# A change to a kernel

A Trainium2 kernel in Tile. Each change is traced through the code before it is run; then its result is given, and at the end why.

## The inputs

From the reference program:

~~~python
D_MODEL = 1024
BATCH = 1
SEQ = 256
DEPTH = 1
N_MIXERS = 2
N_ATTN_LAYERS = (DEPTH + N_MIXERS - 1) // N_MIXERS
N_FOURIER_LAYERS = DEPTH // N_MIXERS
N_DIFF_HEADS = 8
DIFF_HEAD_DIM = D_MODEL // N_DIFF_HEADS // 2
DIFF_V_DIM = 2 * DIFF_HEAD_DIM
Q_BLOCK = 128
N_FOURIER_GROUPS = 4
FOURIER_GROUP_DIM = D_MODEL // N_FOURIER_GROUPS
N_EXPERT_GROUPS = 4
EXPERTS_PER_GROUP = 4
N_EXPERTS = N_EXPERT_GROUPS * EXPERTS_PER_GROUP
EXPERT_TOP_K = 2
D_EXPERT = D_MODEL // 2
N_ADA = 6
ADA_INIT_SCALE = 0.5
EPS = 1e-6
N_ATTN_HEADS = 8
ATTN_HEAD_DIM = 64
KV_LATENT = 256
N_IDX_HEADS = 8
IDX_HEAD_DIM = 32
TOPK_MAX = 256
N_RWKV_HEADS = 8
RWKV_HEAD_DIM = 64
DECAY_LORA = 64
AAA_LORA = 64
GATE_LORA = 160
N_GROUPS = 4
EXPERTS_PER_GROUP_2 = 8
N_EXPERTS_2 = N_GROUPS * EXPERTS_PER_GROUP_2
D_EXPERT_2 = 512
TOP_K_EXPERTS = 2
NORM_EPS = 1e-6
GN_EPS = 64e-5
ATTN_W = N_ATTN_HEADS * ATTN_HEAD_DIM
RWKV_W = N_RWKV_HEADS * RWKV_HEAD_DIM
IDX_Q_W = N_IDX_HEADS * IDX_HEAD_DIM
def setup_inputs(seed=0):
    out = dict(first_inputs(seed))
    for name, value in second_inputs(seed + 1).items():
        if name != "x":
            out[name + "_2"] = value
    return out
def setup_inputs(seed=0):
    import zlib
    import numpy as np
    out = dict(_drawn_inputs(seed))
    spreads = {}
    factors = {'norm_mix': 6.666,
     'norm_ffn': 4.158,
     'attn_lam_q1': 3.155,
     'attn_lam_k1': 102.712,
     'attn_lam_q2': 6.639,
     'attn_lam_k2': 8.0,
     'attn_subln': 4.716,
     'router_group_b': 8.0,
     'router_expert_b': 7.964,
     'mix_norm_g_2': 4.313,
     'kv_norm_g_2': 28.621,
     'q_norm_g_2': 30.375,
     'k_norm_g_2': 32.938,
     'rwkv_w2_2': 5.41,
     'rwkv_a0_2': 7.459,
     'rwkv_k_k_2': 200.0,
     'rwkv_k_a_2': 8.0,
     'rwkv_ln_w_2': 200.0,
     'rwkv_ln_b_2': 197.439,
     'moe_norm_g_2': 14.388,
     'router_expert_bias_2': 32.474,
     'rwkv_w0_2': 2.686}
    for name, (base, spread) in spreads.items():
        noise = np.random.default_rng([zlib.crc32(name.encode()), seed]).standard_normal(out[name].shape)
        drawn = base * np.exp(spread * noise) if base else spread * noise
        out[name] = __import__('jax').numpy.asarray(drawn.astype(out[name].dtype))
    for name, factor in factors.items():
        out[name] = (out[name] * factor).astype(out[name].dtype)
    return out
~~~

## The kernel

This version passes the check below. Parts that the changes do not touch are left out, as marked.

~~~python
import contextlib
import math
import concourse.bass as bass
import concourse.tile as tile
from concourse import mybir
from concourse.masks import make_identity
F32 = mybir.dt.float32
F32R = mybir.dt.float32r
I32 = mybir.dt.int32
AF = mybir.ActivationFunctionType
ALU = mybir.AluOpType
AX = mybir.AxisListType
PSUM = bass.MemoryType.PSUM
P = 128
D = 1024
S = 256
# ... lines 17 to 23 stand in the diff
def fl(ap):
    return ap.rearrange("p a s -> p (a s)")
PLAN = ("m idx kv l qa0 k0 qa1 k1 r0 r1 v0 v1 ga0 ga1 ga2 ga3 gr0 gr1 gr2 gr3 wba0 wba1 wbr0 wbr1 wob0 "
        "wob1 wob2 wob3")
class Ctx:
    pass
class Units:
    def __init__(self, pool, n):
# ... lines 32 to 40 left out
    def get(self, dt=F32):
        t = self.raw()
        v = t.rearrange("p (k s) -> p k s", s=S)
        return (v if dt == F32 else v.bitcast(dt)), t
class Halves:
# ... lines 46 to 48 left out
    def get(self, s=S):
        if not self.list:
            t = self.units.raw()
            self.list += [(t, 0), (t, 1)]
        t, i = self.list.pop(0)
        v = t[:, 1024 * i:1024 * i + 1024].rearrange("p (k s) -> p k s", s=s)
        self.names[id(v)] = t, i, v
        return v
    def free(self, *vs):
        for v in vs:
            t, i, _ = self.names.pop(id(v))
            for e in self.list:
                if e[0] is t:
                    self.list.remove(e)
                    self.units.give(t)
                    break
            else:
                self.list.append((t, i))
    def close(self):
        assert not self.names and not self.list
class Stream:
# ... lines 70 to 72 left out
    def size(self, n, newest=False):
        while len(self.slots) > n:
            self.units.give(self.slots.pop(-1 if newest else 0))
        self.slots[:0] = [self.units.raw() for _ in range(n - len(self.slots))]
    def grow(self):
        self.slots += [self.units.raw() for _ in range(len(self.units.list))]
# ... lines 79 to 81 left out
    def get(self, name):
        return self.asked.pop(name) if name in self.asked else self.load(name)
    def load(self, name):
        src, k = self.items.pop(name)
        t = self.slots.pop(0)
        self.slots.append(t)
        v = t[:, :src.shape[1]]
        self.nc.sync.dma_start(v, src)
        return v.rearrange("p (k n) -> p k n", k=k)
def run(gen):
    for _ in gen:
        pass
def weave(*gens, fill=None, ratio=0.0, waits=0.0):
    live = [[0.0, i, g, w] for i, (g, w) in enumerate(gens)]
# ... lines 96 to 119 left out
def setup(c, tp):
    nc, cp = c.nc, c.const
    V, G = nc.vector, nc.gpsimd
    c.ident = cp.tile([P, P], F32, name="ident")
    make_identity(nc, c.ident)
    c.ones = cp.tile([P, P], F32, name="ones")
    V.memset(c.ones, 1.0)
    c.c32 = cp.tile([P, 1], F32, name="c32")
    V.memset(c.c32, 1.0 / 32)
    c.o32 = cp.tile([P, P], F32, name="o32")
    V.memset(c.o32, 1.0 / 32)
    c.iota = cp.tile([P, P], F32, name="iota")
    c.iota32 = cp.tile([P, P], F32, name="iota32")
# ... lines 133 to 137 left out
    c.sel = cp.tile([P, 2, 32], F32, name="sel")
    for a in range(2):
        V.tensor_tensor(c.sel[:, a], c.ident[:, 64 * a:64 * a + 32], c.ident[:, 64 * a + 32:64 * a + 64], ALU.add)
    c.tri = cp.tile([P, P], F32, name="tri")
    G.memset(c.tri, 1.0)
    G.affine_select(out=c.tri, in_=c.tri, pattern=[[1, P]], compare_op=ALU.is_gt,
                    fill=0.0, base=0, channel_multiplier=-1)
    c.rev = cp.tile([P, 32], F32, name="rev")
    ri = tp.tile([P, 32], I32, name="rev_i")
    G.iota(ri, pattern=[[-1, 32]], base=64, channel_multiplier=0)
    V.tensor_copy(c.rev, ri)
    di = tp.tile([P, 2, S], I32, name="di")
    G.iota(di, pattern=[[P, 2], [-1, S]], base=0, channel_multiplier=1)
    c.negD = cp.tile([P, 2, S], F32, name="negD")
    V.tensor_copy(c.negD, di)
    V.scalar_tensor_tensor(out=c.negD, in0=c.negD, scalar=-1.0, in1=c.negD, op0=ALU.mult, op1=ALU.min)
# ... lines 154 to 157 left out
def load_late(c, tp):
    nc, cp, I = c.nc, c.const, c.I
    lm = tp.tile([P, 4, 64], F32, name="lm")
    for i, nm in enumerate(["attn_lam_q1", "attn_lam_q2", "attn_lam_k1", "attn_lam_k2"]):
# ... lines 162 to 165 left out
    nc.vector.tensor_reduce(ls, lp, AX.X, ALU.add)
    nc.scalar.activation(ls, ls, AF.Exp)
    c.lam = cp.tile([P, 1], F32, name="lam")
# ... lines 169 to 171 left out
    c.subg = cp.tile([P, 1], F32, name="subg")
    nc.vector.tensor_scalar(c.subg, c.col["subln"], 1.0 - lam_init, None, ALU.mult)
def late_pools(c):
    c.const2 = c.stack.enter_context(c.tc.tile_pool(name="const2", bufs=1))
def load_router1(c):
    nc, cp, I = c.nc, c.const2, c.I
    c.rw1 = cp.tile([P, KD, 20], F32, name="rw1")
    nc.scalar.dma_start(c.rw1.rearrange("p k n -> p (k n)"), I["router1"])
    c.rb1 = cp.tile([P, 20], F32, name="rb1")
    nc.scalar.dma_start(c.rb1, I["router1_b"].partition_broadcast(P))
def masks2(c):
    nc, I = c.nc, c.I
    V, G = nc.vector, nc.gpsimd
# ... lines 185 to 196 left out
    nf = c.col["norm_final"].unsqueeze(2).to_broadcast([P, KD, 16])
    V.tensor_tensor(c.nfw[:, :, 16:32], nf, nf, ALU.mult)
    c.nfsel, ni = c.unf[:, 256:258], c.unf[:, 258:259].bitcast(I32)
    G.iota(ni, pattern=[[0, 1]], base=0, channel_multiplier=1)
# ... lines 201 to 203 left out
    c.zr = [new(2, P) for _ in range(3)]
# ... lines 205 to 213 left out
    i4 = c.ident.rearrange("p (g m) -> p g m", g=4)
    for h in range(2):
        V.tensor_copy(c.hb2[:, :, h], i4[:, :, h:h + 1].to_broadcast([P, 4, 64]))
    c.mlt = new(2, 64)
    G.memset(c.mlt, 1.0)
    for h in range(2):
        for i, op in ((0, ALU.is_gt), (1, ALU.is_ge)):
            G.affine_select(out=c.mlt[H2[h], i], in_=c.mlt[H2[h], i], pattern=[[1, 64]], compare_op=op,
                            fill=0.0, base=0, channel_multiplier=-1)
    c.lev = new(6, 64)
    pi, ti, a, b = (fl(c.zr[0])[:, 64 * i:64 * i + 64].bitcast(I32) for i in range(4))
    G.iota(pi, pattern=[[0, 64]], base=0, channel_multiplier=1)
    G.iota(ti, pattern=[[1, 64]], base=0, channel_multiplier=0)
    V.tensor_scalar(pi, pi, 63, None, ALU.bitwise_and)
    def level(dst, si, ti, l):
        V.tensor_scalar(a, si, l, 1, ALU.logical_shift_right, ALU.bitwise_or)
        V.tensor_scalar(b, ti, l, None, ALU.logical_shift_right)
        V.tensor_tensor(dst, a, b, ALU.is_equal)
        V.tensor_scalar(a, si, l, None, ALU.logical_shift_right)
        V.tensor_tensor(a, a, b, ALU.is_equal)
        V.tensor_tensor(dst, dst, a, ALU.subtract)
        V.tensor_scalar(dst, dst, 0.0, None, ALU.max)
    for l in range(6):
        level(c.lev[:, l], ti, pi, l)
    c.nlev = new(2, 64)
    V.tensor_scalar(c.nlev[:, 0], c.lev[:, 0], -1.0, None, ALU.mult)
# ... lines 240 to 243 left out
    c.eye = c.const2.tile([P, 64], F32, name="eye")
    V.tensor_tensor(c.eye, c.ident[:, 0:64], c.ident[:, 64:128], ALU.add)
# ... lines 246 to 249 left out
    for r in range(4):
        G.tensor_copy(c.rep[32:64, 32 * r:32 * r + 32], c.ident[32:64, 32:64])
    c.cm = new(2, S)
    G.memset(c.cm, 0.0)
    G.affine_select(out=c.cm, in_=c.cm, pattern=[[P, 2], [-1, S]], compare_op=ALU.is_ge,
                    fill=NEG, base=0, channel_multiplier=1)
# ... lines 256 to 262 left out
def setup2(c):
    nc, cp, I = c.nc, c.const2, c.I
    V, G = nc.vector, nc.gpsimd
# ... lines 266 to 304 left out
    ps = bank(c)
# ... lines 306 to 309 left out
    row = c.small.tile([P, 512], F32, name="mvsum", bufs=1)
# ... lines 311 to 315 left out
        row = matvec_rows(c, cond, [c.st.get(nm + "a"), c.st.get(nm + "b")])
# ... lines 317 to 326 left out
    V = nc.vector
# ... lines 328 to 333 left out
    for (_, f), eng in zip(jobs, engs):
# ... lines 335 to 377 left out
        ps = bank(c)
        for i, row in enumerate(rows):
# ... lines 380 to 389 left out
    V = c.nc.vector
    V.tensor_scalar(y.bitcast(I32), v.bitcast(I32), -0.5, float(0x5f3759df), ALU.mult, ALU.add)
    for _ in range(3):
        V.tensor_tensor(z, y, y, ALU.mult)
        V.scalar_tensor_tensor(out=z, in0=z, scalar=-0.5, in1=v, op0=ALU.mult, op1=ALU.mult)
        V.scalar_tensor_tensor(out=y, in0=z, scalar=1.5, in1=y, op0=ALU.add, op1=ALU.mult)
def token_sum(c, sq, kn, pool, w=None, sel=None):
    nc = c.nc
    ps = bank(c)
# ... lines 399 to 421 left out
    ps = bank(c)
# ... lines 423 to 439 left out
def modulated(c, src, rs, A, B, pool, out=None, hi=None, lo=None, ks=range(KD), each=None):
# ... lines 441 to 463 left out
        self.c, self.plan, self.free = c, plan, free
        self.tiles, self.users = {}, {}
# ... lines 466 to 485 left out
    def get(self, name):
        assert self.plan[self.taken][0] == name, (name, self.plan[self.taken])
        self.taken += 1
        self.prepare(self.taken - self.done)
        w = self.tiles.pop(name)
        self.prepare(1)
        return w
# ... lines 493 to 499 left out
        if any(f is u for f in self.free):
# ... lines 501 to 508 left out
def fm3(c, ps, w, c0, n, x, kn=KD):
# ... lines 510 to 514 left out
def fm3g(c, ps, w, c0, n, x, kn=KD):
# ... lines 516 to 521 left out
def fm(c, ps, w, c0, n, x, kn=KD):
# ... lines 523 to 526 left out
    V, A, T = nc.vector, nc.scalar, nc.tensor
    yield -2.0
    ps = bank(c)
# ... lines 530 to 558 left out
    V, A = c.nc.vector, c.nc.scalar
# ... lines 560 to 567 left out
    T = c.nc.tensor
    ps = [pool.tile([P, 512], F32, name=f"e{i}") for i in range(6)]
# ... lines 570 to 586 left out
def attention1(c, x, o, qkv, ap, sps, pop):
    nc, st = c.nc, c.st
    V, A, G, T = nc.vector, nc.scalar, nc.gpsimd, nc.tensor
# ... lines 590 to 653 left out
    def norm(po, al):
        ss = ap.tile([P, 4], F32, name="oss", bufs=2)
        on = ap.tile([P, 4, P], F32, name="on", bufs=2)
        p4 = po.rearrange("p t j d -> p (t j) d")
# ... lines 658 to 669 left out
        A.activation(oh, pt, AF.Copy, scale=c.subg)
        V.scalar_tensor_tensor(out=ol, in0=pt, scalar=c.subg, in1=oh.bitcast(F32), op0=ALU.mult, op1=ALU.subtract)
# ... lines 672 to 699 left out
        self.c, self.x, self.name, self.ps = c, x, name, ps
# ... lines 701 to 737 left out
        c, T = self.c, self.c.nc.tensor
# ... lines 739 to 755 left out
        c, V = self.c, self.c.nc.vector
# ... lines 757 to 780 left out
    ps = bank(c)
# ... lines 782 to 787 left out
        self.c, self.ps, self.rb, self.G, self.E, self.first, self.cap = c, ps, rb, G, E, first, cap
        self.pool = pool
        self.NE = NE = G * E
        T = self.T
# ... lines 792 to 801 left out
        V = self.c.nc.vector
# ... lines 803 to 810 left out
        c, nc, T, G, E, NE = self.c, self.c.nc, self.T, self.G, self.E, self.NE
        V = nc.vector
# ... lines 813 to 831 left out
        A = self.A = T([P, 2, NE], "A")
# ... lines 833 to 845 left out
        nc, T = self.c.nc, self.T
# ... lines 847 to 853 left out
        c, nc, NE, A = self.c, self.c.nc, self.NE, self.A
# ... lines 855 to 865 left out
        nc, T, NE, gs = self.c.nc, self.T, self.NE, self.gs
        V = nc.vector
# ... lines 868 to 877 left out
def dispatch(c, ep, tok, slot, e0, n, cap, xe, low=None):
# ... lines 879 to 887 left out
    per = 512 // m
    nb = KD // per
    for b0 in range(0, nb, 4):
        bs = [(kp, bank(c)) for kp in range(b0, min(b0 + 4, nb))]
        for i, h in enumerate(tok):
            for kp, ps in bs:
# ... lines 894 to 898 left out
                for jj in range(per) if i else ():
                    k = per * kp + jj
                    o, src = xe[:, k], ps[:, jj * m:(jj + 1) * m]
# ... lines 902 to 906 left out
def hidden(c, ep, pg, cap):
# ... lines 908 to 917 left out
    p4 = pt[:, :4 * w].rearrange("p (f a s) -> p f a s", f=4, a=2)
# ... lines 919 to 939 left out
def gated(c, ep, py, gc, gt, qs=(0, 1)):
# ... lines 941 to 967 left out
def load_gain(c, ap, pool):
    gt = pool.tile([P, 512], F32, name="gt")
    for q in range(2):
        c.nc.scalar.dma_start(gt[H2[q]], ap[5 * D + 512 * q:5 * D + 512 * (q + 1)].partition_broadcast(64))
    return gt
def to_features(c, acc):
    def add(yy, PT, stop=False, qs=(0, 1)):
        for q in qs:
            for b in range(4):
                fb = 4 * q + b
                c.nc.tensor.matmul(acc[:, fb // 2, (fb % 2) * S:(fb % 2 + 1) * S], yy[:, q, b * P:(b + 1) * P], PT,
                                   start=False, stop=stop, skip_group_check=True)
    return add
def to_rows(c, acc):
    def add(yy, PT, stop=False, qs=(0, 1)):
        for q in qs:
            for t in range(2):
                c.nc.tensor.matmul(acc[:, 2 * t + q], PT[:, t * P:(t + 1) * P], yy[:, q],
                                   start=False, stop=stop, skip_group_check=True)
    return add
def experts(c, pfx, NE, tok, slot, gate, add, cap, ep, gt, at={}, end=lambda q: None):
# ... lines 989 to 994 left out
        py = bank(c)
# ... lines 996 to 1020 left out
        w, py = st.get(f"{pfx}d{e}q{q}"), bank(c)
# ... lines 1022 to 1055 left out
def block1(c, xT):
    nc, tc, st, I = c.nc, c.tc, c.st, c.I
# ... lines 1058 to 1060 left out
    def mv(*parts, hs=(0, 1)):
        for i in parts:
            for h in hs:
                o = slice(8 * i + 4 * h, 8 * i + 4 * h + 4)
# ... lines 1065 to 1070 left out
    his = [un.raw() for _ in range(6)]
    c.sp = Splits(c, [(f"win{w}{q}{h}", "vg") for h in "ab" for w in range(3) for q in range(2)],
                  [(u[:, :1024], u[:, 1024:]) for u in his])
    with tc.tile_pool(name="n1", bufs=1) as np_, tc.tile_pool(name="pe1", bufs=1, space=PSUM) as pe1:
# ... lines 1075 to 1080 left out
        def ready(h):
            o = slice(4 * h, 4 * h + 4)
# ... lines 1083 to 1096 left out
    sums = [usum[:, 512 * i:512 * i + 512] for i in range(4)]
# ... lines 1098 to 1104 left out
    with tc.tile_pool(name="px1", bufs=1, space=PSUM) as px:
        c.banks.append((pl, 1))
        with tc.tile_pool(name="at", bufs=1) as ap, tc.tile_pool(name="sps", bufs=3, space=PSUM) as sps:
# ... lines 1108 to 1111 left out
            proj, heads, done = attention1(c, x, (oh, ol), qkv, ap, sps, banks(c, px, 1, "po"))
# ... lines 1113 to 1118 left out
            def dense():
# ... lines 1120 to 1122 left out
                c.sp.free.append((uxh, uxl))
                c.sp.prepare(1)
                st.ahead([n for n, _ in c.sp.plan if n in st.items])
# ... lines 1126 to 1143 left out
    un.give(*(t for u in c.sp.free for t in u))
    th, tl = (t.rearrange("p (t d) -> p t d", t=2).bitcast(F32R) for t in (uoh, uol))
    with contextlib.ExitStack() as stack:
# ... lines 1147 to 1157 left out
        for b in range(4):
            nc.tensor.matmul(acc[:, b], c.ident, fl(xT[:, 2 * b:2 * b + 2]), start=True, stop=False, skip_group_check=True)
        split_rows(c)
        st.grow()
        add = to_features(c, acc)
# ... lines 1163 to 1174 left out
    ps = bank(c)
    for j in range(2):
        yield from fm3g(c, ps[:, j * S:(j + 1) * S], w, j * P, P, x)
    c.sp.release(name)
    sink(ps)
def shifted(c, ps, out, mu, omu):
    c.nc.scalar.activation(out, ps, AF.Identity, scale=omu)
    c.nc.vector.scalar_tensor_tensor(out=out[:, 1:], in0=ps[:, :S - 1], scalar=mu, in1=out[:, 1:],
# ... lines 1183 to 1188 stand in the diff
        self.gl = rp.tile([P, 2, S], F32, name="gl")
    def mixed(self, x, kw):
        c, gl, col = self.c, self.gl, self.c.col
        w = c.sp.get("m")
        pm = bank(c)
        fm3(c, pm[:, :S], w, 0, P, x)
        c.sp.release("m")
# ... lines 1196 to 1198 left out
    def lora(self, x):
        c, rp, col, sl = self.c, self.rp, self.c.col, self.sl
        V, A, G, T = c.nc.vector, c.nc.scalar, c.nc.gpsimd, c.nc.tensor
# ... lines 1202 to 1209 left out
        for dst, r, b in ((lw, H2[0], col["hw0"]), (th, H2[1], col["ha0"])):
            for bp in range(2):
# ... lines 1212 to 1215 left out
                for j in range(2):
                    A.activation(dst[:, 2 * bp + j], ps[:, j * S:(j + 1) * S], AF.Tanh,
                                 bias=b[:, 2 * bp + j:2 * bp + j + 1], scale=0.5)
                yield 0.9
        sl.free(los)
# ... lines 1221 to 1223 left out
        rst = fl(c.reset)
        for b in range(4):
            V.tensor_tensor_scan(cs[:, b], rst, lw[:, b], 0.0, ALU.mult, ALU.add)
        sl.free(lw)
        self.ec, self.en = sl.get(), sl.get()
        A.activation(self.ec, cs, AF.Exp)
        A.activation(self.en, cs, AF.Exp, scale=-1.0)
        sl.free(cs)
        self.dec = rp.tile([P, 16], F32, name="dec")
        V.tensor_copy(self.dec, chunks(self.ec)[:, :, 63])
# ... lines 1234 to 1237 left out
    def project(self, x, early):
        c, rp, col, sl = self.c, self.rp, self.c.col, self.sl
        V, A, G, T = c.nc.vector, c.nc.scalar, c.nc.gpsimd, c.nc.tensor
        def lin(nm, dst, m0):
            for q in range(2):
                def sink(ps):
                    for j in range(2):
                        b = 2 * q + j
                        shifted(c, ps[:, j * S:(j + 1) * S], dst[:, b], col["mu"][:, m0 + b:m0 + b + 1],
# ... lines 1247 to 1256 left out
        sl.free(sq)
        kk, th = sl.get(), self.th
        for i in range(2):
            ps = bank(c)
            for j in range(2):
                T.matmul(ps[:, j * S:(j + 1) * S], fl(c.hb2[:, 2 * i + j]), y, start=True, stop=True)
# ... lines 1263 to 1271 left out
        sl.free(kf)
# ... lines 1273 to 1275 left out
        kkr = self.kkr = self.ukkr.rearrange("p (i a s) -> p i a s", i=16, a=2)
        V.tensor_tensor(kkr[:, :, 0, 1:64], chunks(kk)[:, :, 1:64], chunks(ec)[:, :, 0:63], ALU.mult)
        V.tensor_copy(kkr[:, :, 0, 0:1], chunks(kk)[:, :, 0:1])
        V.tensor_tensor(kkr[:, :, 1], chunks(r), chunks(ec), ALU.mult)
        sl.free(ec)
        bt, kt = sl.get(), sl.get()
        G.tensor_tensor(bt, kk, th, ALU.mult)
        sl.free(kk, th)
        V.tensor_tensor(kt, k, en, ALU.mult)
        V.tensor_tensor(bt, bt, en, ALU.mult)
        sl.free(en)
        self.bt, self.kt = bt, kt
# ... lines 1288 to 1294 left out
        for bp in range(2):
            ps = bank(c)
            T.matmul(ps, c.blk, fl(r[:, 2 * bp:2 * bp + 2]), start=True, stop=True)
            V.tensor_tensor(fl(bon[:, 2 * bp:2 * bp + 2]), ps, fl(v[:, 2 * bp:2 * bp + 2]), ALU.mult)
            yield 0.9
        sl.free(r, k)
        for b in range(4):
            G.tensor_scalar(bon[:, b], bon[:, b], col["ln_b"][:, b:b + 1], None, ALU.add)
    def products(self, pb):
        c, sl = self.c, self.sl
# ... lines 1305 to 1311 stand in the diff
        bc = lambda m, n: m.unsqueeze(1).to_broadcast([P, n, 64])
        half = lambda: pb().rearrange("p (c s) -> p c s", s=64)
        os = [slice(0, 8), slice(8, 16)]
        def prod(src, o1, o2):
            lhs = chunks(src)
# ... lines 1317 to 1341 stand in the diff
            for i in range(8):
                for r_ in H2:
                    T.matmul(ps[r_, i], kkr[r_, o.start + i, 0], chunks(self.bt)[r_, o.start + i], start=True, stop=True)
                if i == 3:
                    yield 1.1 / 2
            V.tensor_tensor(X[:, o], ps, bc(c.nlev[:, 0], 8), ALU.mult)
            V.tensor_tensor(X[:, o], X[:, o], bc(c.eye, 8), ALU.add)
# ... lines 1349 to 1365 stand in the diff
                    for r_ in H2:
                        T.matmul(ps[r_, i], self.akT[r_, o.start + i], self.vt[r_, o.start + i], start=True, stop=True)
                    if i == 3:
# ... lines 1369 to 1386 stand in the diff
                for i in range(8):
                    for r_ in H2:
                        T.matmul(pt[r_, i], Pm[r_, o.start + i], XT[r_, o.start + i], start=True, stop=True)
                    if i == 3:
                        yield 1.1 / 2
# ... lines 1392 to 1409 stand in the diff
        vt, ktt, bb, R, XT = self.vt, self.ktt, self.bb, self.R, self.XT
        half = lambda: pb().rearrange("p (c s) -> p c s", s=64)
        quarter = lambda: pb().rearrange("p (c a s) -> p c a s", c=4, a=2)
        os = [slice(0, 8), slice(8, 16)]
        UG, MQ = R, kkr
        for hp in range(4):
            ps = quarter()
            for ci in range(4):
                for r_ in H2:
                    T.matmul(fl(ps[r_, ci]), XT[r_, 4 * hp + ci], fl(R[r_, 4 * hp + ci]), start=True, stop=True)
                if ci == 1:
                    yield 0.9 / 2
            A.activation(UG[:, 4 * hp:4 * hp + 4], ps, AF.Copy, scale=-1.0)
            yield 0.9 / 2
        sl.free(XT)
# ... lines 1425 to 1454 stand in the diff
            for hp in range(4):
                for r_ in H2:
                    T.matmul(ps[r_, hp], MQ[r_, 4 * hp + ci, 0], N[r_, 4 * hp + ci - 1], start=True, stop=True)
            V.tensor_tensor(N4[:, :, ci], N4[:, :, ci], ps[:, 0:4], ALU.add)
            yield 0.65
            yield -0.85
        yT = self.yT = sl.get()
# ... lines 1462 to 1478 stand in the diff
        c, rp, col, yT, sl = self.c, self.rp, self.c.col, self.yT, self.sl
        V, A, G, T = c.nc.vector, c.nc.scalar, c.nc.gpsimd, c.nc.tensor
        sq = sl.get()
        for bp in range(2):
            ps = bank(c)
            y2 = fl(yT[:, 2 * bp:2 * bp + 2])
            T.matmul(ps, c.blk, y2, start=True, stop=True)
# ... lines 1486 to 1490 left out
        for bp in range(2):
# ... lines 1492 to 1497 left out
            A.copy(fl(g[:, 2 * bp:2 * bp + 2]), ps)
# ... lines 1499 to 1501 left out
        for i in range(2):
            ps = bank(c)
            for j in range(2):
                T.matmul(ps[:, j * S:(j + 1) * S], fl(c.hb2[:, 2 * i + j]), y, start=True, stop=True)
            y2 = fl(yT[:, 2 * i:2 * i + 2])
# ... lines 1507 to 1513 left out
        sl.free(sq, g, self.bon)
def take(gen, n):
    for _ in range(n):
        try:
            yield next(gen)
        except StopIteration:
            return
class Dsa:
    def __init__(self, c, sl, rp):
        self.c, self.sl, self.rp = c, sl, rp
# ... lines 1524 to 1526 left out
    def index(self, x):
        c, sl, rp, kw = self.c, self.sl, self.rp, self.kw
        V, A, G, T = c.nc.vector, c.nc.scalar, c.nc.gpsimd, c.nc.tensor
        qi, ki = self.idx[:, 0:2], self.idx[:, 2]
        yield from lin_block(c, "idx", x, lambda ps: A.copy(fl(qi), ps))
        ps = bank(c)
        T.matmul(ps[:, :S], c.rep[32:64], kw[32:64], start=True, stop=True)
        A.copy(ki, ps[:, :S])
        pw = bank(c)
        for t in range(2):
            T.transpose(pw[:, t * 8:t * 8 + 8], kw[64:72, t * P:(t + 1) * P], c.ident[64:72, 64:72])
        wi = rp.tile([P, 2, 8], F32, name="wi")
        V.tensor_scalar(fl(wi), pw[:, 0:16], 32 ** -0.5 * 8 ** -0.5, None, ALU.mult)
        self.wi = wi
        yield 0.5
    def topk(self):
        c, sl, rp = self.c, self.sl, self.rp
        V, A, G, T = c.nc.vector, c.nc.scalar, c.nc.gpsimd, c.nc.tensor
# ... lines 1545 to 1547 left out
        for t in range(2):
            n = (t + 1) * P
            sc, wk = fl(scs[:, 0:4])[:, t * P:t * P + n], fl(pens)[:, t * P:t * P + n]
            for hp in range(4):
                ps = bank(c)
                for j in range(2):
                    rr = slice(32 * hp, 32 * hp + 32)
                    T.matmul(ps[:, j * n:(j + 1) * n], qi[rr, j, t * P:(t + 1) * P], ki[rr, :n],
                             start=True, stop=True)
                rl = rls[:, 2 * (hp % 2):2 * (hp % 2) + 2]
                A.activation(rl[:, :, :n], ps[:, :2 * n].rearrange("p (j s) -> p j s", j=2), AF.Relu)
                for j in range(2):
                    h = hp + 4 * j
# ... lines 1561 to 1571 left out
        sl.free(rls, self.idx)
        self.scs, self.picked = scs, True
    def head_norm(self, x, g, n):
        c, sl, rp = self.c, self.sl, self.rp
        V, A, G, T = c.nc.vector, c.nc.scalar, c.nc.gpsimd, c.nc.tensor
# ... lines 1577 to 1581 left out
        sl.free(sq)
        yield -1.0
        for i in range(2):
            ps = bank(c)
            for j in range(2):
                T.matmul(ps[:, j * S:(j + 1) * S], fl(c.hb2[:, 2 * i + j]), y, start=True, stop=True)
# ... lines 1588 to 1592 left out
    def qkv(self, x):
        c, sl, rp = self.c, self.sl, self.rp
        V, A, G, T = c.nc.vector, c.nc.scalar, c.nc.gpsimd, c.nc.tensor
        kvs = sl.get()
        kv, sq = kvs[:, 0:2], kvs[:, 2:4]
        yield from lin_block(c, "kv", x, lambda ps: V.tensor_copy(fl(kv), ps))
# ... lines 1599 to 1603 left out
        for q in range(2):
            yield from lin_block(c, f"qa{q}", x, lambda ps: A.copy(fl(qT[:, 2 * q:2 * q + 2]), ps))
# ... lines 1606 to 1617 left out
        for bp in range(2):
# ... lines 1619 to 1621 left out
            A.copy(fl(kT[:, 2 * bp:2 * bp + 2]), ps)
# ... lines 1623 to 1629 left out
        sl.free(kvs)
        own.size(0)
        yield from self.head_norm(kT, c.col["kg"], 1)
    def heads(self, pb):
        c, sl, rp = self.c, self.sl, self.rp
        V, A, G, T = c.nc.vector, c.nc.scalar, c.nc.gpsimd, c.nc.tensor
# ... lines 1636 to 1639 left out
        three = [sl.get(512) for _ in range(2)]
        pen = fl(self.pens)
        def scores(h):
            rr, hp = H2[h % 2], h // 2
            ps = pb()
            sc = three[0][:, h % 2]
            mx = rp.tile([P, 4], F32, name="dmx", bufs=2)
            for t in range(2):
                n = (t + 1) * P
                o = slice(t * P, t * P + n)
                T.matmul(ps[:, o], qT[rr, hp, t * P:(t + 1) * P], kT[rr, hp, :n], start=True, stop=True)
                V.tensor_tensor_reduce(out=sc[:, o], in0=ps[:, o], in1=pen[:, o], scale=-2.0 ** -(h + 1), scalar=3.0e38,
                                       op0=ALU.add, op1=ALU.min, accum_out=mx[:, t:t + 1])
            for t in range(2):
                o = slice(t * P, t * P + (t + 1) * P)
                A.activation(sc[:, o], sc[:, o], AF.Exp, bias=mx[:, t:t + 1], scale=-1.0, accum_out=mx[:, 2 + t:3 + t])
            V.reciprocal(mx[:, 2:4], mx[:, 2:4])
            for t in range(2):
                o = slice(t * P, t * P + (t + 1) * P)
                G.tensor_scalar(sc[:, o], sc[:, o], mx[:, 2 + t:3 + t], None, ALU.mult)
            return sc
        def rest(h, sc):
            rr, hp = H2[h % 2], h // 2
            pt = pb()
            for s in range(3):
                T.transpose(pt[:, s * P:(s + 1) * P], sc[:, s * P:(s + 1) * P], c.ident)
            pT = three[1][:, h % 2]
            A.copy(pT[:, :3 * P], pt[:, :3 * P])
            yield 0.33
            yield -1.17
            po = pb()
# ... lines 1671 to 1674 left out
            V.tensor_copy(oT[rr, hp], po[rr, :S])
# ... lines 1676 to 1685 left out
        sl.free(self.scs, qT, kT, v, *three)
# ... lines 1687 to 1694 left out
def block2(c, acc, out):
    nc, tc, st, I = c.nc, c.tc, c.st, c.I
    V, A, G, T = nc.vector, nc.scalar, nc.gpsimd, nc.tensor
# ... lines 1698 to 1700 left out
    (xh, uxh), (xl, uxl) = (un.get(F32R) for _ in range(2))
# ... lines 1702 to 1707 left out
    with tc.tile_pool(name="n2", bufs=1) as np_:
# ... lines 1709 to 1718 left out
        V.scalar_tensor_tensor(out=v[:, :, 1], in0=v[:, :, 0], scalar=EPS, in1=v[:, :, 1], op0=ALU.mult, op1=ALU.add)
# ... lines 1720 to 1729 left out
    with tc.tile_pool(name="hp2", bufs=1) as hp, tc.tile_pool(name="rp", bufs=1) as rp:
        c.sp.free += [(hp.tile([P, 2048], F32, name=f"hi{i}"), un.raw()) for i in range(2)]
        sl = Halves(un)
# ... lines 1733 to 1743 left out
        def branch(br, of):
            while br not in ready:
                yield -0.3
            src = of()
# ... lines 1748 to 1753 left out
            for q in range(2):
# ... lines 1755 to 1757 left out
                for fp in range(2):
# ... lines 1759 to 1762 left out
                    t2 = fl(th[br][:, b:b + 2])
                    V.scalar_tensor_tensor(out=t2, in0=t2, scalar=1.0, in1=ps, op0=ALU.add, op1=ALU.mult)
                    if br == "r":
                        o = slice(b, b + 2)
# ... lines 1767 to 1795 left out
        with tc.tile_pool(name="pj", bufs=2, space=PSUM) as pj, tc.tile_pool(name="pb", bufs=1, space=PSUM) as pbp:
# ... lines 1797 to 1828 left out
        un.give(*(l for _, l in c.sp.free))
    th_, tl_ = (t.rearrange("p (t d) -> p t d", t=2).bitcast(F32R) for t in (uxh, uxl))
    with stack:
# ... lines 1832 to 1843 left out
        add = to_rows(c, acc)
# ... lines 1845 to 1847 left out
        def end(q):
            for t, (copy, dma) in enumerate(((V.tensor_copy, nc.sync), (A.copy, nc.scalar))):
                f = c.xe[:, 512 * (2 * q + t):512 * (2 * q + t + 1)]
                copy(f, acc[:, 2 * t + q])
# ... lines 1852 to 1854 left out
def tiles():
    it = {}
    a = slice(None)
# ... lines 1858 to 1860 left out
    def cols(name, key, x0, n):
        for q in range(n):
            w(f"{name}{q}", key, (a, slice(x0 + 256 * q, x0 + 256 * q + 256)))
    for b, x in (("a", ""), ("b", "_2")):
        for i in range(12):
            cs = slice(512 * i, 512 * (i + 1))
            if b == "a" or i < 4:
                for h in range(2):
                    w(f"ad{b}{i}{'ab'[h]}", f"ada_w{x}", (slice(512 * h, 512 * (h + 1)), cs), k=4)
            else:
                for h in range(4):
                    w(f"ad{b}{i}{h}", f"ada_w{x}", (slice(256 * h, 256 * (h + 1)), cs), k=2)
    for p in range(3):
        for q in range(4):
            cs = slice(D * p + 256 * q, D * p + 256 * (q + 1))
            for h in range(2) if q < 2 else ():
                w(f"win{p}{q}{'ab'[h]}", "attn_w_in", (slice(512 * h, 512 * (h + 1)), cs), k=4)
# ... lines 1878 to 1881 left out
    w("m", i, (a, slice(2856, 2888)), (a, slice(1024, 1120)))
    w("l", i, (a, slice(2600, 2856)))
    w("idx", i, (a, slice(768, 1024)))
    w("kv", i, (a, slice(512, 768)))
# ... lines 1886 to 1891 left out
    for q in range(2):
        cs = slice(512 * q, 512 * (q + 1))
# ... lines 1894 to 1896 left out
    for pfx, n, x in (("x", 16, ""), ("y", 32, "_2")):
        for e in range(n):
            for h in range(2):
                hs = slice(512 * h, 512 * (h + 1))
                w(f"{pfx}g{e}{h}", f"expert_w_gate{x}", (e, hs), k=4)
                w(f"{pfx}u{e}{h}", f"expert_w_up{x}", (e, hs), k=4)
                w(f"{pfx}d{e}{h}", f"expert_w_down{x}", (e, slice(256 * h, 256 * (h + 1))), k=2)
        for q in range(2):
            w(f"{pfx}d{n - 1}q{q}", f"expert_w_down{x}", (n - 1, a, slice(512 * q, 512 * (q + 1))), k=4)
# ... lines 1906 to 1915 left out
def columns(vec):
    return sum(n for _, n in vec)
# ... lines 1918 to 1927 left out
    one = {n: np.asarray(a) for n, a in inputs.items() if a.size}
    one = {n: a if n == "norm_final" else a[0] for n, a in one.items()}
# ... lines 1930 to 1948 left out
    for key, at, k in tiles().values():
# ... lines 1950 to 1954 left out
    for name, (key, at, k) in tiles().items():
# ... lines 1956 to 1962 left out
def width(key, at):
    s = at[-1]
    if isinstance(s, slice) and s.start is not None and (len(at) == 3 or not key.startswith("expert")):
        return s.stop - s.start
    return {"w_kv_up_2": 1024}.get(key, 1024 if "down" in key else 512)
def build(tc, I, out):
    c = Ctx()
    nc = tc.nc
    c.tc, c.nc, c.I = tc, nc, I
    with tc.tile_pool(name="const", bufs=1) as c.const, \
            tc.tile_pool(name="units", bufs=1) as upool, \
            tc.tile_pool(name="small", bufs=2) as c.small, \
            tc.tile_pool(name="ps", bufs=2, space=PSUM) as c.ps, contextlib.ExitStack() as c.stack:
        c.banks = [(c.ps, 2)]
        c.turn = 0
        c.un = Units(upool, NU)
        c.st = Stream(nc, weights(I), c.un)
        xT, c.uxT = c.un.get()
        c.st.size(7)
        with tc.tile_pool(name="ld", bufs=1) as lp:
            nc.sync.dma_start(c.uxT, I["x"])
            load_vectors(c)
            setup(c, lp)
        acc = block1(c, xT)
        block2(c, acc, out)
# ... lines 1988 to 1994 stand in the diff
        aps[name] = nc.dram_tensor("in_" + name, a.shape, mybir.dt.from_np(a.dtype), kind="ExternalInput").ap()
    out = nc.dram_tensor("out_0", (1, S, D), F32, kind="ExternalOutput").ap()
    with tile.TileContext(nc) as tc:
        build(tc, aps, out)
    r = run_bass_kernel_spmd(nc, [arrays], core_ids=[0])
    return r.results[0]["out_0"]
~~~

## The check

Each version is built for the chip and then run in the instruction-level simulator with its race detector on. The run must end, and the outputs must be finite and agree with the reference within bounds. A version can fail by a data race, a semaphore race, a deadlock, NaN or inf, wrong values, a read of memory that it has not written, or a refusal by the build. The simulator fills memory that was never written with NaN and refuses most reads of bytes that still belong to an earlier tile. Tile gives a tile its slot at its first write; tiles of one tag take their slots in the order in which the code first writes them, while other ready work may be reordered; a deadlock over slots is found when the kernel is built. The race detector takes semaphore waits and drains, with what follows from them, as order. Queue order serves between TensorE's matmuls and transposes, except in the row-tile case below; on another engine it does not order a compute instruction's write after an earlier compute instruction's read, whatever the distance. It also counts as data races, when nothing orders them, two engines on one PSUM bank and 32-partition quadrant, reads included; two matmuls from different row tiles of one tiling mode into one bank and quadrant; and two Pool instructions in which different Q7 cores both read or both write the same 16 partitions, the cores being counted from each operand's start partition. A wait on an engine's compute instruction covers its earlier compute instructions. Most reads of SBUF or PSUM bytes last written under another tensor's name are refused, padding included.

## Change 1, to the kernel above

~~~diff
--- before.py
+++ after.py
@@ -17,7 +17,7 @@
 KD = D // P
 EPS = 1e-6
 NEG = -1.0e30
-NU = 21
+NU = 22
 H2 = [slice(0, 64), slice(64, 128)]
 def kpn(ap):
     return ap.rearrange("(k p) n -> p k n", p=P)
@@ -1183,6 +1183,8 @@
                                      op0=ALU.mult, op1=ALU.add)
 def chunks(t):
     return t.rearrange("p b (c s) -> p (b c) s", s=64)
+def quads(hp, c2):
+    return [(4 * hp + 2 * c2 + c, h, 4 * hp + 2 * c2 + h) for c in range(2) for h in range(2)]
 class Rwkv:
     def __init__(self, c, sl, rp):
         self.c, self.sl, self.rp = c, sl, rp
@@ -1305,7 +1307,7 @@
         V, A, G, T = c.nc.vector, c.nc.scalar, c.nc.gpsimd, c.nc.tensor
         kkr = self.kkr
         two = lambda t: t.rearrange("p (i a s) -> p i a s", i=16, a=2)
-        abT, X, XT, Pm = (sl.get(64) for _ in range(4))
+        abT, abX, X, XT, Pm = (sl.get(64) for _ in range(5))
         self.ubb = c.un.raw()
         self.XT, bb = XT, two(self.ubb)
         self.bb = bb
@@ -1317,25 +1319,20 @@
             for hp in range(4):
                 ps = pb()
                 p4 = ps.rearrange("p (c a s) -> p c a s", c=4, a=2)
-                for ci in range(4):
-                    i = 4 * hp + ci
-                    for r_ in H2:
-                        T.matmul(fl(p4[r_, ci]), lhs[r_, i], fl(kkr[r_, i]), start=True, stop=True)
-                    if ci == 1:
-                        yield 0.9 / 2
+                for c2 in range(2):
+                    for i, h, j in quads(hp, c2):
+                        T.matmul(fl(p4[H2[i % 2], j % 4]), lhs[H2[h], i], fl(kkr[H2[h], i]), start=True, stop=True)
+                    yield 0.3
                 for o, a in ((o1, 0), (o2, 1)):
                     V.tensor_tensor(o[:, 4 * hp:4 * hp + 4], p4[:, :, a], bc(c.mlt[:, a], 4), ALU.mult)
-                yield 0.9 / 2
-        def tokens(src, dst, cp):
+        def turned(src, dst, cp):
             for o in os:
                 ps = half()
-                for i in range(8):
-                    for r_ in H2:
-                        T.matmul(ps[r_, i], src[r_, o.start + i], c.ident[r_, r_], start=True, stop=True)
-                    if i == 3:
-                        yield 1.1 / 2
+                for i in range(0, 8, 2):
+                    T.transpose(fl(ps[:, i:i + 2]), src[:, o.start + i:o.start + i + 2], c.ident)
+                    if i % 4:
+                        yield 0.3
                 cp(dst[:, o], ps)
-                yield 1.1 / 2
         yield from prod(self.bt, abT, bb[:, :, 1])
         for o in os:
             ps = half()
@@ -1349,17 +1346,26 @@
             G.tensor_tensor(XT[:, o], abT[:, o], bc(c.nlev[:, 1], 8), ALU.mult)
             G.tensor_tensor(XT[:, o], XT[:, o], bc(c.eye, 8), ALU.add)
             yield 1.1 / 2
+        for o in os:
+            ps = half()
+            for i in range(8):
+                for r_ in H2:
+                    T.matmul(ps[r_, i], chunks(self.bt)[r_, o.start + i], kkr[r_, o.start + i, 0], start=True, stop=True)
+                if i == 3:
+                    yield 1.1 / 2
+            A.copy(abX[:, o], ps)
+            yield 1.1 / 2
+        sl.free(abT)
         def others():
-            yield from tokens(chunks(self.bt), bb[:, :, 0], A.copy)
+            yield from turned(chunks(self.bt), bb[:, :, 0], A.copy)
             sl.free(self.bt)
             vt, ktt = self.vt, self.ktt = chunks(self.v), chunks(self.kt)
-            yield from tokens(vt, vt, A.copy)
+            yield from turned(vt, vt, A.copy)
             self.akT, self.bkT = sl.get(64), sl.get(64)
             yield from prod(self.kt, self.akT, self.bkT)
-            yield from tokens(ktt, ktt, A.copy)
+            yield from turned(ktt, ktt, A.copy)
             self.uR = c.un.raw()
             self.R = two(self.uR)
-            yield from tokens(kkr[:, :, 0], self.R[:, :, 1], A.copy)
             for o in os:
                 ps = half()
                 for i in range(8):
@@ -1369,18 +1375,19 @@
                         yield 1.1 / 2
                 A.copy(self.R[:, o, 0], ps)
                 yield 1.1 / 2
+            A.copy(self.akT, kkr[:, :, 0])
+            yield from turned(self.akT, self.R[:, :, 1], A.copy)
             sl.free(self.akT)
         side = others()
         for l in range(1, 6):
             for o in os:
                 ps = half()
-                for i in range(8):
-                    for r_ in H2:
-                        T.matmul(ps[r_, i], abT[r_, o.start + i], X[r_, o.start + i], start=True, stop=True)
-                    if i == 3:
-                        yield 1.1 / 2
+                for hp in (o.start // 4, o.start // 4 + 1):
+                    for c2 in range(2):
+                        for i, h, j in quads(hp, c2):
+                            T.matmul(ps[H2[i % 2], j - o.start], abX[H2[h], i], X[H2[h], i], start=True, stop=True)
+                    yield 0.35
                 V.tensor_tensor(Pm[:, o], ps, bc(c.lev[:, l], 8), ALU.mult)
-                yield 1.1 / 2
                 yield from take(side, 2)
             for o in os:
                 pt = half()
@@ -1392,18 +1399,12 @@
                 yield 1.1 / 2
                 V.tensor_tensor(XT[:, o], XT[:, o], pt, ALU.subtract)
                 yield from take(side, 2)
-            for o in os if l < 5 else ():
-                px = half()
-                for i in range(8):
-                    for r_ in H2:
-                        T.matmul(px[r_, i], XT[r_, o.start + i], c.ident[r_, r_], start=True, stop=True)
-                    if i == 3:
-                        yield 1.1 / 2
-                A.copy(X[:, o], px)
-                yield 1.1 / 2
-                yield from take(side, 2)
+            if l < 5:
+                for _ in turned(XT, X, A.copy):
+                    yield 0.3
+                    yield from take(side, 1)
         yield from side
-        sl.free(abT, X, Pm)
+        sl.free(abX, X, Pm)
     def chunk_chain(self, pb):
         c, rp, kkr, sl = self.c, self.rp, self.kkr, self.sl
         V, A, G, T = c.nc.vector, c.nc.scalar, c.nc.gpsimd, c.nc.tensor
@@ -1425,30 +1426,27 @@
         N = sl.get(64)
         for hp in range(4):
             ps = quarter()
-            for ci in range(4):
-                i = 4 * hp + ci
-                for r_ in H2:
-                    T.matmul(fl(ps[r_, ci]), UG[r_, i, 1], fl(bb[r_, i]), start=True, stop=True)
-                if ci == 1:
-                    yield 0.9 / 2
+            for c2 in range(2):
+                for i, h, j in quads(hp, c2):
+                    r_ = H2[i % 2]
+                    T.matmul(fl(ps[H2[h], i % 4]), UG[r_, j, 1], fl(bb[r_, j]), start=True, stop=True)
+                yield 0.3
             o = slice(4 * hp, 4 * hp + 4)
             V.tensor_tensor(MQ[:, o, 0], ps[:, :, 0], c.eye.unsqueeze(1).to_broadcast([P, 4, 64]), ALU.add)
             V.tensor_tensor(MQ[:, o, 1], ps[:, :, 1], kkr[:, o, 1], ALU.add)
             o1 = slice(4 * hp + 1, 4 * hp + 4)
             G.tensor_tensor(MQ[:, o1], MQ[:, o1],
                             self.dec[:, 4 * hp:4 * hp + 3].unsqueeze(2).unsqueeze(3).to_broadcast([P, 3, 2, 64]), ALU.mult)
-            yield 0.9 / 2
         for o in os:
             ps = half()
-            for i in range(8):
-                k = o.start + i
-                for r_ in H2:
-                    T.matmul(ps[r_, i], ktt[r_, k], vt[r_, k], start=True, stop=False)
-                    T.matmul(ps[r_, i], bb[r_, k, 0], UG[r_, k, 0], start=False, stop=True)
-                if i == 3:
-                    yield 3.0 / 2
+            q4 = [quads(hp, c2) for hp in (o.start // 4, o.start // 4 + 1) for c2 in range(2)]
+            for z, (a, b) in enumerate(((ktt, vt), (bb[:, :, 0], UG[:, :, 0]))):
+                for q in q4:
+                    for i, h, j in q:
+                        T.matmul(ps[H2[h], i - o.start], a[H2[i % 2], j], b[H2[i % 2], j], start=z == 0, stop=z == 1,
+                                 skip_group_check=True)
+                    yield 0.2
             A.copy(N[:, o], ps)
-            yield 3.0 / 2
         N4 = N.rearrange("p (h c) s -> p h c s", c=4)
         for ci in (1, 2):
             ps = half()
@@ -1462,17 +1460,19 @@
         yc = chunks(yT)
         for o in os:
             ps = half()
-            for i in range(8):
-                k = o.start + i
-                for r_ in H2:
-                    T.matmul(ps[r_, i], vt[r_, k], self.bkT[r_, k], start=True, stop=False)
-                    T.matmul(ps[r_, i], UG[r_, k, 0], bb[r_, k, 1], start=False, stop=k % 4 == 0)
-                    if k % 4:
-                        T.matmul(ps[r_, i], N[r_, k - 1], MQ[r_, k, 1], start=False, stop=True)
-                if i == 3:
-                    yield 3.9 / 2
+            q4 = [quads(hp, c2) for hp in (o.start // 4, o.start // 4 + 1) for c2 in range(2)]
+            for z, (a, b) in enumerate(((vt, self.bkT), (UG[:, :, 0], bb[:, :, 1]))):
+                for q in q4:
+                    for i, h, j in q:
+                        T.matmul(ps[H2[h], i - o.start], a[H2[i % 2], j], b[H2[i % 2], j], start=z == 0,
+                                 stop=z == 1 and i % 4 == 0, skip_group_check=True)
+                    yield 0.2
+            for i in range(o.start, o.stop):
+                for r_ in H2 if i % 4 else ():
+                    T.matmul(ps[r_, i - o.start], N[r_, i - 1], MQ[r_, i, 1], start=False, stop=True, skip_group_check=True)
+                if i % 4 == 3:
+                    yield 0.4
             V.tensor_copy(yc[:, o], ps)
-            yield 3.9 / 2
         sl.free(self.v, self.kt, self.bkT, N)
         c.un.give(self.uR, self.ubb, self.ukkr)
     def finish(self):
@@ -1988,7 +1988,7 @@
 def kernel(**inputs):
     import concourse.bacc as bacc
     from concourse.bass_utils import run_bass_kernel_spmd
-    nc = bacc.Bacc("TRN2", target_bir_lowering=False, num_devices=1)
+    nc = bacc.Bacc("TRN2", target_bir_lowering=False, num_devices=1, dynamic_dma_scratch_size=4096)
     arrays, aps = {}, {}
     for name, a in lay_out(inputs).items():
         arrays["in_" + name] = a
~~~

### Trace

1. Hunks in diff order.
 - `NU` goes from 21 to 22: one more SBUF unit.
 - `quads` is new; it yields `(i, h, j)`.
 - `products` takes five halves, with `abX` new.
 - `prod` places its results through `quads` in one PSUM bank `ps`.
 - `tokens` becomes `turned`, a full 128-row `T.transpose` per chunk pair.
 - A new loop fills `abX` from `bt` and `kkr[..., 0]`, and `abT` is freed earlier.
 - `others` builds `R[:, :, 1]` through a copy in `akT`.
 - The level loop forms `Pm` from `abX` and `X` through `quads`, and `X` by `turned(XT, X)`.
 - `chunk_chain`: MQ, N and yT are formed through `quads`; N and yT are split into passes `z`.
 - `Bacc` receives `dynamic_dma_scratch_size=4096`.

2. Space. A unit is [P, 2048] F32 judging by the `un.raw()` uses, so 8 KiB per partition more. The Trainium skill's SBUF page reserves 16 KiB for DMA descriptors; the new argument names 4096 bytes, which would give back 12 KiB if it sizes that reserve. The total cannot be formed from the printed lines. The extra `abX` takes half a unit, and freeing `abT` before `others` returns half a unit. No shortage shows here.

3. `quads(0, 0)` by hand: c=0 gives (0, 0, 0) and (0, 1, 1); c=1 gives (1, 0, 0) and (1, 1, 1). `quads(0, 1)` gives (2,0,2), (2,1,3), (3,0,2), (3,1,3). The last, `quads(3, 1)`, gives (14,0,14), (14,1,15), (15,0,14), (15,1,15). So block (i, h) is placed on partitions `H2[i % 2]`, column j. Indices stay within 16.

4. Does that layout agree with `turned`? It transposes `src[:, i:i+2]`, partitions (h, p) and columns (c, s), into partitions (c, s) and columns (h, p). Block (i+c, h) lands at half c, column i+h. The layout is the same, so operands such as `bb[r_, j]` and `UG[r_, j, 1]` in the chain pair up. Shapes: each transpose writes 128 fp32 columns, and four of them fill the 512 of a bank. The layouts are consistent.

5. Which PE tiles do the `prod` matmuls use? The line is `T.matmul(fl(p4[H2[i % 2], j % 4]), lhs[H2[h], i], fl(kkr[H2[h], i]), start=True, stop=True)`. The contraction covers 64 partitions starting at 64h, so the row tile is h. The output starts at partition 64·(i % 2), so the column tile is i % 2.
 - (0,0,0): row tile 0, output partitions 0-63, columns 0-127.
 - (0,1,1): row tile 64, output partitions 0-63, columns 128-255.
 - (1,0,0): row tile 0, output partitions 64-127, columns 0-127.
 - (1,1,1): row tile 64, output partitions 64-127, columns 128-255.
 `ps = pb()` is one bank for all of `hp`, so the first two write quadrants 0 and 1 of the same bank from different row tiles.

6. Is anything between those two? They are adjacent in the TensorE stream: the `yield 0.3` comes after all four. A yield lets another generator issue work but inserts no wait. Disjoint columns do not help, because the clash is by bank and quadrant. The Trainium skill's PSUM page says that two TensorE writes from different row tiles of one tiling mode into one bank × quadrant raise a collision. Tile leaves two TensorE instructions to queue order, and the check does not accept queue order across row tiles. The removed code wrote `p4[r_, ci]` from `lhs[r_, i]`, where row tile 0 met only quadrants 0-1 and row tile 64 only 2-3. The replacement loses that separation. This is a data race, on the first trip of the first `prod`.

7. Middle and last trips of `prod`: at hp=2, c2=0, (8,0,8) and (8,1,9) both target partitions 0-63 of one bank; at hp=3, c2=1, (15,0,14) and (15,1,15) both target 64-127. The pattern is identical each time.

8. The X loop after it, and the new `abX` loop: `ps[r_, i]` with operands on `r_`. Row tile equals output half, so there is no crossing. `abX` is written for all 16 chunks by `A.copy` before the level loop reads it. `abT` is last read by `G.tensor_tensor(XT...)` and `prod` before its free. This place is clean.

9. `turned`: contraction over 128 partitions, a single full row tile, fp32 in and out. In `turned(vt, vt)` each copy overwrites only the eight chunks already transposed. `A.copy(self.akT, kkr[:, :, 0])` overwrites `akT` after the R matmuls that read it; Tile tracks that write after read. Nothing fails here.

10. Level loop: `T.matmul(ps[H2[i % 2], j - o.start], abX[H2[h], i], X[H2[h], i], ...)` has the step 5 crossing again. In MQ, `ps[H2[h], i % 4]` with `UG[r_, j, 1]`, r_ = `H2[i % 2]`: (0,0,0) uses row tile 0 and (1,0,0) row tile 64, both into partitions 0-63 of one bank. N and yT repeat it.

11. Accumulation flags in N: pass z=0 issues all 16 matmuls with `start=z == 0` before pass z=1 adds. A start matmul clears the written bits of the whole bank on its quadrants. For h=0, chunks 0 to 7 each clear the bits the previous one set; after the pass only chunk 7's columns keep them. At z=1, chunk 0 finds its bit clear and overwrites, losing `ktt`·`vt`; only chunk 7 adds. The same holds for h=1. `skip_group_check=True` merely silences a check. So N is wrong for seven of eight chunks, and yT loses its first product likewise. In yT, the `N[r_, i - 1]` term then adds normally, because z=1 sets bits without clearing; it also adds from another row tile than the earlier passes where `i % 2` differs from the half. These are wrong values, reached after the race.

12. Weighing. Two faults stand: the row-tile collision, certain on every schedule and met in the first `prod` of `products`; and the lost partial sums in `chunk_chain`, later in the stream. A refusal over space or the scratch argument is not shown by any printed line. The forecast is a data race reported on the `prod` bank, between the matmuls for (0,0,0) and (0,1,1).

Verdict before the run: it fails with a data race (chance of passing: 3 in 100).

### Result

The version failed with a data race.

~~~text
PsumBankConflict: PSUM bank conflict (core 0): PE WRITE(b_4903) and the earlier PE WRITE(b_4903) both use PSUM bank 4, partitions 0-31, and nothing orders them: the earlier instruction is PE instruction #2512 and engine PE is only synchronized with PE instructions through #2461. PSUM collision: two Tensor Engine matmuls from different row tiles (stationary operands at SBUF partitions 0 and 64, tiling mode 64x64) write the same PSUM bank quadrant (partitions 0-63 and 0-63) without ordering. The PE array runs different row tiles of one tiling mode concurrently; on trn2 this is NRT error 1004 (PSUM_COLLISION) at 4 or more fp32 columns per matmul and silently wrong sums at 1-2 columns.
Prior Instruction I-4904 :  PE Matmult out=[dt.float32@b_4903_set:[[512, 64], [1, 128]]] in=[dt.float32@u19_4705_set:[[2048, 64], [1, 128]], dt.float32@u0_4436_set:[[2048, 64], [1, 64]]] start_tensor_calc=True stop_tensor_calc=True tile_size=(64, 64) tile_position=(0, 0) 
Current Instruction I-4905 :  PE Matmult out=[dt.float32@b_4903_set+128:[[512, 64], [1, 128]]] in=[dt.float32@u19_4705_set+131072:[[2048, 64], [1, 128]], dt.float32@u0_4436_set+131072:[[2048, 64], [1, 64]]] start_tensor_calc=True stop_tensor_calc=True tile_size=(64, 64) tile_position=(64, 0) 
~~~

## Trying a fix

Steps 5 and 6 found it: I-4904, at `tile_position=(0, 0)`, and I-4905, at `(64, 0)`, are `quads` blocks (0,0,0) and (0,1,1). Each bank needs one row tile. Step 10's places need this too; step 11's passes need adjacent start and stop.

~~~diff
--- before.py
+++ after.py
@@ -1184,6 +1184,6 @@
 def chunks(t):
     return t.rearrange("p b (c s) -> p (b c) s", s=64)
-def quads(hp, c2):
-    return [(4 * hp + 2 * c2 + c, h, 4 * hp + 2 * c2 + h) for c in range(2) for h in range(2)]
+def pairs(t):
+    return t.rearrange("p (m c) s -> p m c s", c=2)
 class Rwkv:
     def __init__(self, c, sl, rp):
@@ -1317,13 +1317,15 @@
         def prod(src, o1, o2):
             lhs = chunks(src)
-            for hp in range(4):
+            for g, h in ((0, 0), (0, 1), (1, 0), (1, 1)):
                 ps = pb()
                 p4 = ps.rearrange("p (c a s) -> p c a s", c=4, a=2)
-                for c2 in range(2):
-                    for i, h, j in quads(hp, c2):
-                        T.matmul(fl(p4[H2[i % 2], j % 4]), lhs[H2[h], i], fl(kkr[H2[h], i]), start=True, stop=True)
-                    yield 0.3
+                for m in range(4):
+                    for z in range(2):
+                        i = 8 * g + 2 * m + z
+                        T.matmul(fl(p4[H2[z], m]), lhs[H2[h], i], fl(kkr[H2[h], i]), start=True, stop=True)
+                    if m % 2:
+                        yield 0.3
                 for o, a in ((o1, 0), (o2, 1)):
-                    V.tensor_tensor(o[:, 4 * hp:4 * hp + 4], p4[:, :, a], bc(c.mlt[:, a], 4), ALU.mult)
+                    V.tensor_tensor(pairs(o)[:, 4 * g:4 * g + 4, h], p4[:, :, a], bc(c.mlt[:, a], 4), ALU.mult)
         def turned(src, dst, cp):
             for o in os:
@@ -1381,12 +1383,11 @@
         side = others()
         for l in range(1, 6):
-            for o in os:
+            for h in range(2):
                 ps = half()
-                for hp in (o.start // 4, o.start // 4 + 1):
-                    for c2 in range(2):
-                        for i, h, j in quads(hp, c2):
-                            T.matmul(ps[H2[i % 2], j - o.start], abX[H2[h], i], X[H2[h], i], start=True, stop=True)
-                    yield 0.35
-                V.tensor_tensor(Pm[:, o], ps, bc(c.lev[:, l], 8), ALU.mult)
+                for i in range(16):
+                    T.matmul(ps[H2[i % 2], i // 2], abX[H2[h], i], X[H2[h], i], start=True, stop=True)
+                    if i % 8 == 7:
+                        yield 0.35
+                V.tensor_tensor(pairs(Pm)[:, :, h], ps, bc(c.lev[:, l], 8), ALU.mult)
                 yield from take(side, 2)
             for o in os:
@@ -1425,27 +1426,31 @@
         sl.free(XT)
         N = sl.get(64)
-        for hp in range(4):
-            ps = quarter()
-            for c2 in range(2):
-                for i, h, j in quads(hp, c2):
-                    r_ = H2[i % 2]
-                    T.matmul(fl(ps[H2[h], i % 4]), UG[r_, j, 1], fl(bb[r_, j]), start=True, stop=True)
-                yield 0.3
-            o = slice(4 * hp, 4 * hp + 4)
-            V.tensor_tensor(MQ[:, o, 0], ps[:, :, 0], c.eye.unsqueeze(1).to_broadcast([P, 4, 64]), ALU.add)
-            V.tensor_tensor(MQ[:, o, 1], ps[:, :, 1], kkr[:, o, 1], ALU.add)
-            o1 = slice(4 * hp + 1, 4 * hp + 4)
-            G.tensor_tensor(MQ[:, o1], MQ[:, o1],
-                            self.dec[:, 4 * hp:4 * hp + 3].unsqueeze(2).unsqueeze(3).to_broadcast([P, 3, 2, 64]), ALU.mult)
-        for o in os:
+        for g in range(2):
+            o = slice(4 * g, 4 * g + 4)
+            for z in range(2):
+                ps = quarter()
+                for m in range(4):
+                    for h in range(2):
+                        j = 8 * g + 2 * m + h
+                        T.matmul(fl(ps[H2[h], m]), UG[H2[z], j, 1], fl(bb[H2[z], j]), start=True, stop=True)
+                    if m % 2:
+                        yield 0.3
+                V.tensor_tensor(pairs(MQ[:, :, 0])[:, o, z], ps[:, :, 0],
+                                c.eye.unsqueeze(1).to_broadcast([P, 4, 64]), ALU.add)
+                V.tensor_tensor(pairs(MQ[:, :, 1])[:, o, z], ps[:, :, 1], pairs(kkr[:, :, 1])[:, o, z], ALU.add)
+            for hp in (2 * g, 2 * g + 1):
+                o1 = slice(4 * hp + 1, 4 * hp + 4)
+                G.tensor_tensor(MQ[:, o1], MQ[:, o1],
+                                self.dec[:, 4 * hp:4 * hp + 3].unsqueeze(2).unsqueeze(3).to_broadcast([P, 3, 2, 64]),
+                                ALU.mult)
+        for z in range(2):
             ps = half()
-            q4 = [quads(hp, c2) for hp in (o.start // 4, o.start // 4 + 1) for c2 in range(2)]
-            for z, (a, b) in enumerate(((ktt, vt), (bb[:, :, 0], UG[:, :, 0]))):
-                for q in q4:
-                    for i, h, j in q:
-                        T.matmul(ps[H2[h], i - o.start], a[H2[i % 2], j], b[H2[i % 2], j], start=z == 0, stop=z == 1,
-                                 skip_group_check=True)
-                    yield 0.2
-            A.copy(N[:, o], ps)
+            for j in range(16):
+                r_, out = H2[z], ps[H2[j % 2], j // 2]
+                T.matmul(out, ktt[r_, j], vt[r_, j], start=True, stop=False)
+                T.matmul(out, bb[r_, j, 0], UG[r_, j, 0], start=False, stop=True)
+                if j % 4 == 3:
+                    yield 0.4
+            A.copy(pairs(N)[:, :, z], ps)
         N4 = N.rearrange("p (h c) s -> p h c s", c=4)
         for ci in (1, 2):
@@ -1459,19 +1464,22 @@
         yT = self.yT = sl.get()
         yc = chunks(yT)
+        for z in range(2):
+            ps = half()
+            for j in range(16):
+                r_, out = H2[z], ps[H2[j % 2], j // 2]
+                T.matmul(out, vt[r_, j], self.bkT[r_, j], start=True, stop=False)
+                T.matmul(out, UG[r_, j, 0], bb[r_, j, 1], start=False, stop=True)
+                if j % 4 == 3:
+                    yield 0.4
+            V.tensor_copy(pairs(yc)[:, :, z], ps)
         for o in os:
             ps = half()
-            q4 = [quads(hp, c2) for hp in (o.start // 4, o.start // 4 + 1) for c2 in range(2)]
-            for z, (a, b) in enumerate(((vt, self.bkT), (UG[:, :, 0], bb[:, :, 1]))):
-                for q in q4:
-                    for i, h, j in q:
-                        T.matmul(ps[H2[h], i - o.start], a[H2[i % 2], j], b[H2[i % 2], j], start=z == 0,
-                                 stop=z == 1 and i % 4 == 0, skip_group_check=True)
-                    yield 0.2
             for i in range(o.start, o.stop):
                 for r_ in H2 if i % 4 else ():
-                    T.matmul(ps[r_, i - o.start], N[r_, i - 1], MQ[r_, i, 1], start=False, stop=True, skip_group_check=True)
+                    T.matmul(ps[r_, i - o.start], N[r_, i - 1], MQ[r_, i, 1], start=True, stop=True)
                 if i % 4 == 3:
                     yield 0.4
-            V.tensor_copy(yc[:, o], ps)
+            for k in (o.start + 1, o.start + 5):
+                V.tensor_tensor(yc[:, k:k + 3], yc[:, k:k + 3], ps[:, k - o.start:k - o.start + 3], ALU.add)
         sl.free(self.v, self.kt, self.bkT, N)
         c.un.give(self.uR, self.ubb, self.ukkr)
~~~

Grouping by head half in `prod` and `Pm`, and by chunk parity in MQ, N and yT, gives each bank quadrant one row tile without extra simultaneous banks. Adjacent start/stop pairs keep both sums. The carried N product gets its own banks and a vector add. Risks are splitting strided views through `pairs`, an index slip, bank slots under changed scheduling, and a hidden fault elsewhere in the new layout; the index mapping recounts correctly, so success is likely. Chance of passing: 82 in 100.

The patched version passed the check.

The pass confirms the patch as a whole; it was not run on a chip, and no hunk was tested alone. It cures the fault: in the rewritten places each bank quadrant takes its writes from one row tile, and the new layout stays. "Each bank needs one row tile" in the try is stricter than the rule: the bank of the carried `N` by `MQ` product takes both row tiles, each in its own quadrants. Nor must start and stop be adjacent: for these fp32 matmuls, with `skip_group_check=True` as in change 1, it is enough for the sums that no other start falls on the bank and quadrant between them. The patch gives up mixing row tiles in the other rewritten banks, the split passes of N and yT, and the `N` by `MQ` sum in PSUM, now a VectorE add. The printed lines show no further place to mend.

## Why change 1 failed

The rule, from the Trainium skill's PSUM page and the message: different row tiles of one tiling mode may not write one bank and quadrant unordered. Queue order does not serve there. Before the change, `p4[r_, ci]` was written from `lhs[r_, i]`, so each row tile kept its own quadrants.

A second fault stood behind the race in N and yT, as step 11 recounts. A matmul with the start flag clears the written bits of its whole bank on its quadrants, and a later one without it overwrites where the bit is clear. A partial sum is therefore kept only if no other start falls there before its addition.

On a chip. The page measured error 1004 at four or more fp32 columns per matmul, and these matmuls write 128, so the chip would be harmed as well.

The trace in hindsight. The forecast of a data race was right. Steps 5 and 6 decided it, naming the pair, the row tiles and the shared bank before the run.

Step 8 is false in "`abT` is last read by `G.tensor_tensor(XT...)` and `prod`": `prod` writes `abT` as `o1` and does not read it. The early free still follows its last printed reader.

Step 2's 12 KiB rests on a guess about the scratch argument; the build got past space, so the doubt about space is closed.

Step 10's other crossings and step 11's lost sums recount correctly, but no run reported them. The patched version removes both: one row tile per bank quadrant in the rewritten places, and each `start=True, stop=False` matmul followed at once by its `start=False, stop=True` partner.

To carry over. When a change moves the operands or outputs of matmuls that use only part of the array's rows, list row tile, tiling mode, bank and output quadrant for every matmul with no wait or drain between it and the others, and check that no bank and quadrant receives two row tiles of one tiling mode unordered. Where accumulation is split into passes over one bank, count the start flags per bank and quadrant too.
